# A change to a kernel

A Trainium2 kernel in raw Bass. Each change is traced through the code before it is run; then its result is given, and at the end why.

## The inputs

From the reference program:

~~~python
D_MODEL = 1024
BATCH = 1
SEQ = 512
DEPTH = 2
N_A_LAYERS = DEPTH // 2
N_B_LAYERS = DEPTH - N_A_LAYERS
Q_BLOCK = 128
NEG_INF = -1e30
NORM_EPS = 1e-6
NSA_HEADS = 16
NSA_GROUPS = 4
NSA_HPG = NSA_HEADS // NSA_GROUPS
NSA_DH = 64
CMP_BLOCK = 32
CMP_STRIDE = 16
CMP_HIDDEN = 256
SLC_BLOCK = 64
SLC_TOP = 16
WINDOW = 512
FORCE_SCORE = 1e4
NSA_IN_WIDTH = NSA_HEADS * NSA_DH + 6 * NSA_GROUPS * NSA_DH + 3 * NSA_HEADS
MLA_HEADS = 8
QK_NOPE = 128
QK_ROPE = 64
MLA_V = 128
Q_LORA = 384
KV_LORA = 256
ROPE_THETA = 10000.0
FFN_HIDDEN = -(-8 * D_MODEL // (3 * 256)) * 256
_gather_bg = jax.vmap(jax.vmap(lambda src, idx: src[idx]))
N_MIXERS = 2
N_GDN_LAYERS = (DEPTH + N_MIXERS - 1) // N_MIXERS
N_GLA_LAYERS = DEPTH // N_MIXERS
CHUNK = 64
CONV_K = 4
GDN_HEADS = 8
GDN_DK = 128
GDN_DV = 256
GDN_KEY = GDN_HEADS * GDN_DK
GDN_VAL = GDN_HEADS * GDN_DV
GDN_QKV = 2 * GDN_KEY + GDN_VAL
GDN_IN = GDN_QKV + GDN_VAL + 2 * GDN_HEADS
GLA_HEADS = 4
GLA_DK = 128
GLA_DV = 256
def setup_inputs(seed=0):
    out = dict(first_inputs(seed))
    for name, value in second_inputs(seed + 1).items():
        if name != "x":
            out[name + "_2"] = value
    return out
def setup_inputs(seed=0):
    import zlib
    import numpy as np
    out = dict(_drawn_inputs(seed))
    spreads = {}
    factors = {'a_attn_norm': 3.999,
     'a_q_norm': 8.0,
     'a_kcmp_norm': 8.0,
     'a_kslc_norm': 8.0,
     'a_kwin_norm': 8.0,
     'a_cmp_pos_k': 8.0,
     'a_cmp_pos_v': 5.612,
     'a_cmp_k_b1': 8.0,
     'a_cmp_v_b1': 8.0,
     'kv_norm': 8.0,
     'kv_c_norm': 8.0,
     'kv_k_norm': 8.0,
     'b_attn_norm': 8.0,
     'b_q_a_norm': 8.0,
     'b_q_norm': 8.0,
     'gdn_norm_w_2': 8.0,
     'gla_b_gk_2': 6.682,
     'gla_norm_w_2': 8.0}
    for name, (base, spread) in spreads.items():
        noise = np.random.default_rng([zlib.crc32(name.encode()), seed]).standard_normal(out[name].shape)
        drawn = base * np.exp(spread * noise) if base else spread * noise
        out[name] = jnp.asarray(drawn.astype(out[name].dtype))
    for name, factor in factors.items():
        out[name] = (out[name] * factor).astype(out[name].dtype)
    return out
~~~

## The kernel

This version passes the check below. Parts that the changes do not touch are left out, as marked.

~~~python
from contextlib import ExitStack
import numpy as np
import concourse.bass as bass
from concourse import mybir
P = 128
F32, F32R = mybir.dt.float32, mybir.dt.float32r
ALU = mybir.AluOpType
ACT = mybir.ActivationFunctionType
AX_X = mybir.AxisListType.X
T = 512
D = 1024
TT = T // P
DC = D // P
BIG = 3e32
HEADS, GROUPS, DH = 16, 4, 64
# ... lines 16 to 23 left out
FFN = 2816
FC = FFN // P
GDN_HEADS, GDN_DK, GDN_DV = 8, 128, 256
GLA_HEADS, GLA_DK, GLA_DV, GLA_RANK = 4, 128, 256, 16
NORM_EPS, LN_EPS, RMS_EPS, L2_EPS = 1e-6, 1e-5, 1e-6, 1e-6
DEEP_ALPHA = 4.0 ** 0.25
TILES = 16
PANEL = TILES * P
SLOTS = 4
VEC = {}
def vec_layout():
    at = 0
# ... lines 36 to 51 left out
    def begin(self, i, per, first=0):
# ... lines 53 to 63 left out
        self.done = [0] * SLOTS
# ... lines 65 to 71 left out
def build_in(nc, io, ctx):
    def sb(name, *shape):
        return ctx.enter_context(nc.sbuf_tensor(name + "_sb", [P, *shape], F32))
    def sb_parts(name, *shape):
        with nc.sbuf_tensor(name + "_sb", [P, *shape], F32) as plain:
            pass
        return plain, ctx.enter_context(nc.sbuf_tensor(name + "_parts", [P, *shape], F32R))
    half = [""]
    sems = {}
    def S(name):
        if name not in sems:
            sems[name] = nc.alloc_semaphore(name + half[0])
        return sems[name]
    xT = sb("xT", DC, T)
    hT, h_hi = sb_parts("hT", DC, T)
    ring, lo_ring = zip(*[sb_parts(f"panel{s}", TILES, P) for s in range(SLOTS)])
    vec = sb("vec", NVEC)
    ident = sb("ident", P)
# ... lines 90 to 96 left out
    hi_ring = [ctx.enter_context(nc.sbuf_tensor(f"panel{s}_upper", [P, TILES, P], F32R)) for s in range(SLOTS)]
# ... lines 98 to 101 left out
    ps = ctx.enter_context(nc.psum_tensor("ps", [P, 8, 512], F32))
    carved = [0]
    def fresh(at=0):
# ... lines 105 to 107 left out
        at = carved[0]
# ... lines 109 to 130 left out
    landed = [nc.alloc_semaphore(f"panel{s}_landed") for s in range(SLOTS)]
    used = [nc.alloc_semaphore(f"panel{s}_used") for s in range(SLOTS)]
    split = [nc.alloc_semaphore(f"panel{s}_split") for s in range(SLOTS)]
    sp_panels, pe_panels, pe_splits, act_panels, dve_panels = [Panels() for _ in range(5)]
    def load_panel(sp, slot, src, tiles, i=0):
        sp.wait_ge(used[slot], sp_panels.done[slot] + i + 1)
        sp.dma_start(ring[slot][:, 0:tiles, :], src).then_inc(landed[slot], 16)
    def panel_ready(pe, slot, i=0):
        pe.wait_ge(landed[slot], (i + pe_panels.done[slot] + 1) * 16)
        return ring[slot]
    def panel_done(eng, panels, slot, i=0):
# ... lines 142 to 146 left out
    def high(out, src):
        return nc.vector.tensor_copy(out, src)
    def low(out, src, hi, engine=nc.vector):
        return engine.tensor_tensor(out, src, hi.bitcast(F32), ALU.subtract)
# ... lines 151 to 155 left out
    def split_panel(dve, link, slot, i=0):
        dve.wait_ge(landed[slot], (i + dve_panels.done[slot] + 1) * 16)
        link(high(hi_ring[slot][:, :, :], ring[slot][:, :, :]))
        low(lo_ring[slot][:, :, :], ring[slot][:, :, :], hi_ring[slot][:, :, :]).then_inc(split[slot], 1)
    def split_ready(pe, slot, i=0):
# ... lines 161 to 173 left out
    NPAIR = HEADS // 2
    NB = 3
    NJ = CMP_BLOCK
# ... lines 177 to 192 left out
    gates = take(TT, 3 * HEADS)
# ... lines 194 to 200 left out
    kcmp_st = take(P)
    kc_sum, q_gain = take(1), take(1)
    n_eps, n_rstd, n_r = take(TT), take(TT), take(TT)
    n_ss = [take(TT, GROUPS) for _ in range(2)]
    n_inv = [take(TT, GROUPS) for _ in range(2)]
    psum, pmin = [take(4) for _ in range(NB)], [take(4) for _ in range(NB)]
    prob = [take(2, T) for _ in range(NB)]
    pT = [take(2, T) for _ in range(2)]
    n_staging = [prob[n // 2][:, n % 2, :] for n in range(4)]
    n_sqs = [prob[2][:, n, :] for n in range(2)]
# ... lines 211 to 216 left out
    PAIR_STEPS = len(STEP_PIECES)
    STEPS = NPAIR * PAIR_STEPS
    PIECE = 2 * P
# ... lines 220 to 242 left out
        before = [u for u in range(w) if TURNS[u][2] == TURNS[w][2]]
# ... lines 244 to 279 left out
    def pair_step(v):
        pair, rest = divmod(v, PAIR_STEPS)
        pieces, at = [], 0
        for t, br in STEP_PIECES[rest]:
            pieces.append((t, br, at, (t + 1) * P))
            at += (t + 1) * P
        assert at == T
        return pair, pieces
    def ops_before(v):
        return sum(2 * len(STEP_PIECES[u % PAIR_STEPS]) for u in range(v))
# ... lines 290 to 296 left out
        first = flat2(ring[0][:, :, :])
# ... lines 298 to 327 left out
    def pe_nsa(pe):
# ... lines 329 to 331 left out
        def turned(last):
            last.then_inc(S("n_turn"), 1)
# ... lines 334 to 342 left out
        def unit(p, hb):
            slot, i = nsa_slot(p)
            if hb == 0:
                pe.wait_ge(split[slot], pe_splits.done[slot] + sum(q % SLOTS == slot and not N_W1 <= q < N_Q1 for q in range(1, p + 1)))
# ... lines 347 to 356 left out
                pe.wait_ge(S("n_v_saved"), TT + 2 * hb + 2)
            elif p == N_Q[2]:
# ... lines 359 to 367 stand in the diff
                    cols = slice(k * KV_COLS, (k + 1) * KV_COLS)
                    last = mm3(ps[:, N_BANK[p] + hb, unit_cols(t)], x, (w_hi[:, cols], w_lo[:, cols]), k == 0, k == DC - 1)
            last.then_inc(used[slot] if hb else S("n_unit"), 1)
        def turn_keys(p, t):
            await_staged(pe, (p, t))
            await_turn_bank(pe, (p, t))
            for g in range(GROUPS):
                last = nc.tensor.transpose(ps[:, turn_bank((p, t)), tok(g)], staging_of((p, t))[:, tok(g)], ident[:])
            turned(last)
# ... lines 377 to 391 left out
        def compressed_keys():
# ... lines 393 to 408 stand in the diff
            await_turn_read(pe, (N_Q[g], 1))
# ... lines 410 to 415 left out
            turned(last)
# ... lines 417 to 429 left out
        await_turn_bank(pe, "gates")
        for t in range(TT):
            last = nc.tensor.transpose(ps[:, turn_bank("gates"), t * 48:(t + 1) * 48], gate_rows[:, tok(t)], ident[0:3 * HEADS, 0:3 * HEADS])
# ... lines 433 to 478 left out
        def scores(v):
            pair, pieces = pair_step(v)
# ... lines 481 to 485 left out
            else:
                pe.wait_ge(S("n_biased"), ops_before(v - 1))
            for t, br, at, n in pieces:
                for c in range(0, n, PIECE):
                    end = min(c + PIECE, n)
                    for ab in range(2):
                        r = head_rows(ab)
# ... lines 493 to 507 stand in the diff
            if v % PAIR_STEPS == 0:
# ... lines 509 to 514 left out
                rows = slice(pair % 2 * 2 * NJ, (pair % 2 + 1) * 2 * NJ)
                if pair % 2 == 0:
                    await_turn_read(pe, ("pc", pair // 2))
# ... lines 518 to 523 stand in the diff
                        of = br * KV_COLS + pair // 2 * DH
                        last = mm(ps[head_rows(ab), bank, tok(t)], vtok[:, kt, of:of + DH], pT[v % 2][:, ab, at + kt * P:at + (kt + 1) * P],
                                  start=False, stop=br == 1 and kt == t, skip_group_check=True)
            last.then_inc(S("n_valued"), 1)
# ... lines 528 to 559 left out
        for q in range(4):
            p = N_OUT + q
            slot = nsa_slot(p)[0]
            pe.wait_ge(split[slot], pe_splits.done[slot] + sum(o % SLOTS == slot and not N_W1 <= o < N_Q1 for o in range(1, p + 1)))
# ... lines 564 to 577 left out
    def act_nsa(act):
# ... lines 579 to 582 left out
        def upper(p):
            slot, i = nsa_slot(p)
            act.wait_ge(landed[slot], (act_panels.done[slot] + i + 1) * 16)
            nc.scalar.copy(hi_ring[slot][:, :, :], ring[slot][:, :, :]).then_inc(S("n_upper"), 1)
# ... lines 587 to 604 left out
        def save_keys(p, t):
            await_turned(act, (p, t))
            br = p - N_KSL
            nc.scalar.activation(kT[:, br * GROUPS:(br + 1) * GROUPS, tok(t)], ps[:, turn_bank((p, t)), :].rearrange("p (g n) -> p g n", g=GROUPS),
                                 ACT.Copy, scale=V(("kslc_norm", "kwin_norm")[br])).then_inc(S("n_read_a"), 1)
        def save_values(p, t):
            await_unit(act, act_panels, p, t // 2)
            br = p - N_VSL
# ... lines 613 to 628 left out
        def save_pc(g):
            await_turned(act, ("pc", g))
            nc.scalar.copy(pcT[:, g, :], ps[:, turn_bank(("pc", g)), :]).then_inc(S("n_read_a"), 1)
# ... lines 632 to 635 left out
        nc.scalar.copy(flat2(gate_hi[:, :, :]), gate_w).then_inc(S("n_gate_upper"), 1)
# ... lines 637 to 639 left out
        nc.scalar.copy(gate_rows, ps[0:3 * HEADS, turn_bank("gate_rows"), :]).then_inc(S("n_read_a"), 1)
# ... lines 641 to 643 left out
        nc.scalar.activation(n_rstd, n_rstd, ACT.Sqrt).then_inc(S("n_rstd"), 1)
# ... lines 645 to 647 left out
        await_turned(act, "gates")
# ... lines 649 to 681 left out
        square(N_Q0, 1)
        std(N_Q0)
# ... lines 684 to 695 stand in the diff
        square(N_Q[1], 1)
        std(N_Q[1])
# ... lines 698 to 703 left out
        def exps(v):
            pair, pieces = pair_step(v)
            k = 0
            for t, br, at, n in pieces:
                for ab in range(2):
                    act.wait_ge(S("n_biased"), ops_before(v) + k + 1)
                    nc.scalar.activation(prob[v % NB][:, ab, at:at + n], prob[v % NB][:, ab, at:at + n], ACT.Exp, bias=pmin[v % NB][:, k:k + 1],
# ... lines 711 to 720 stand in the diff
        square(N_Q[3], 0)
        exps(0)
# ... lines 723 to 727 left out
        for v in range(STEPS):
            if 2 <= v < STEPS - 1:
# ... lines 730 to 745 left out
    def dve_nsa(dve, link):
        first, first_hi, first_lo = [flat2(r[0][:, :, :]) for r in (ring, hi_ring, lo_ring)]
        for k in range(DC):
            if k % 2 == 0:
                n = k // 2
                cols = slice(n * 2 * KV_COLS, (n + 1) * 2 * KV_COLS)
                if n == 3:
                    dve.wait_ge(landed[0], 16)
# ... lines 754 to 756 left out
                low(first_lo[:, cols], first[:, cols], first_hi[:, cols]).then_inc(S("n_piece_split"), 1)
# ... lines 758 to 762 left out
        def lower(p):
            slot, i = nsa_slot(p)
            dve.wait_ge(S("n_upper"), uppers.index(p) + 1)
            low(lo_ring[slot][:, :, :], ring[slot][:, :, :], hi_ring[slot][:, :, :]).then_inc(split[slot], 1)
        dve.wait_ge(S("n_gate_upper"), 1)
        low(flat2(gate_lo[:, :, :]), gate_w, flat2(gate_hi[:, :, :])).then_inc(S("n_gate_split"), 1)
# ... lines 769 to 833 left out
        def head_bias(pair, ab):
            slope = float(np.float32(2.0 ** (-8.0 * (2 * pair + ab + 1) / HEADS)))
            nc.vector.tensor_scalar(bias_of(pair)[ab], alibi, slope, None, ALU.mult).then_inc(S("n_head_bias"), 1)
# ... lines 837 to 858 left out
        await_turn_read(dve, "gates")
# ... lines 860 to 877 left out
        stage_queries(N_Q0, 0)
        stage_queries(N_Q0, 1)
# ... lines 880 to 901 stand in the diff
        stage_queries(N_Q[1], 0)
        stage_queries(N_Q[1], 1)
# ... lines 904 to 916 left out
        def biased(v):
            pair, pieces = pair_step(v)
# ... lines 919 to 922 left out
            if v >= NB:
                dve.wait_ge(S("n_turned"), v - NB + 1)
            wait_apart(dve, "n_scores", v + 1)
            k = 0
            for t, br, at, n in pieces:
                for ab in range(2):
                    nc.vector.tensor_tensor_reduce(out=prob[v % NB][:, ab, at:at + n], in0=ps[:, 2 * (v % 2) + ab, at:at + n], in1=bias_of(pair)[ab][:, T - n:T],
# ... lines 930 to 965 stand in the diff
        biased(2)
# ... lines 967 to 977 stand in the diff
                cmp_weights(2)
# ... lines 979 to 995 left out
    def pool_nsa(pool):
        def lower(p):
            slot, i = nsa_slot(p)
            wait_apart(pool, "n_upper", uppers.index(p) + 1)
            low(lo_ring[slot][:, :, :], ring[slot][:, :, :], hi_ring[slot][:, :, :], nc.gpsimd).then_inc(split[slot], 1)
        for p in (N_KW, N_VSL, N_VW, N_Q0):
# ... lines 1002 to 1007 stand in the diff
    X11, X21, X22, U1, T2, T3, T4 = range(7)
    def wide(pair):
        return [flat2(part[:, :, :]) for part in pair]
    def piece(pair, n):
        return [part[:, n * KQ * HT:(n + 1) * KQ * HT].rearrange("p (k t) -> p k t", k=KQ) for part in pair]
# ... lines 1013 to 1036 left out
    def act_parts(f, n):
        hi, lo = [flat2(part[f][(X11, X21)[n // 2]]) for part in (x_high, x_low)]
# ... lines 1039 to 1103 left out
        slot = gu_slot(f, b)
# ... lines 1105 to 1134 left out
        slot = gu_slot(f, b)
# ... lines 1136 to 1168 left out
    def pe_ffn(pe, f):
# ... lines 1170 to 1184 left out
        def product(b, name, x, bank, begins):
# ... lines 1186 to 1189 left out
            for k in range(KQ):
                rows = slice(k * P, (k + 1) * P)
# ... lines 1192 to 1278 left out
    def act_ffn(act, f):
# ... lines 1280 to 1285 left out
        def raise_w(b, *names):
            for name in names:
# ... lines 1288 to 1293 left out
                plain, _, hi = weights(f, name, b)
# ... lines 1295 to 1348 left out
    def dve_ffn(dve, link, f, ahead=False):
# ... lines 1350 to 1530 left out
    MH, MP = MLA_HEADS, MLA_HEADS // 2
# ... lines 1532 to 1604 left out
        hi, lo = o_parts(h // 2)
        return hi[:, h % 2, :], lo[:, h % 2, :]
    def m_step(v):
        pair, t = divmod(v, TT)
# ... lines 1609 to 1797 left out
    def act_mla(act):
        def upper(p):
            slot, i = mla_slot(p)
            act.wait_ge(landed[slot], (act_panels.done[slot] + i + 1) * 16)
            hi, w = flat2(hi_ring[slot][:, :, :]), flat2(ring[slot][:, :, :])
            for cols, gain in mla_pieces(p):
                last = nc.scalar.activation(hi[:, cols], w[:, cols], ACT.Copy, scale=gain)
            last.then_inc(S("m_upper"), 1)
# ... lines 1806 to 1898 left out
        def turned(v):
            pair, t, n = m_step(v)
            act.wait_ge(S("m_prob_turned"), v + 1)
            if v >= 2:
                act.wait_ge(S("m_valued"), v - 1)
            nc.scalar.copy(mpT[v % 2][:, :, 0:n], ps[:, 4:6, 0:n]).then_inc(S("m_pT"), 1)
# ... lines 1905 to 1908 left out
        def upper_out(n):
# ... lines 1910 to 1912 left out
            rows = slice(n % 4 * 4, n % 4 * 4 + 4)
# ... lines 1914 to 1926 left out
        at = q_inv[:, :, b * TT:(b + 1) * TT]
        nc.scalar.activation(at, at, ACT.Sqrt).then_inc(S("m_q_std"), 1)
    def dve_mla_tail(dve, link):
        def lower(p):
            slot, i = mla_slot(p)
            dve.wait_ge(S("m_upper"), p + 1)
            hi, lo, w = [flat2(r[slot][:, :, :]) for r in (hi_ring, lo_ring, ring)]
# ... lines 1934 to 1940 left out
    def dve_mla(dve, link, lower):
# ... lines 1942 to 2029 left out
        for n in range(QR_FIRST, Q_FIRST):
# ... lines 2031 to 2036 left out
            out, turned = [at.rearrange("p (h d) -> p h d", h=MH) for at in (staging[m % 4], rope_b)]
# ... lines 2038 to 2082 left out
        def weighted(v):
            pair, t, n = m_step(v)
            dve.wait_ge(S("m_exp"), v + 1)
            link(nc.vector.reciprocal(msum[v % 3], msum[v % 3]))
            for ab in range(2):
                last = nc.vector.tensor_scalar(mprob[v % 3][:, ab, 0:n], mprob[v % 3][:, ab, 0:n], msum[v % 3][:, ab:ab + 1], None, ALU.mult)
            last.then_inc(S("m_weighted"), 1)
        def lower_o(v):
            pair, t, n = m_step(v)
            hi, lo = o_parts(pair)
            dve.wait_ge(S("m_o_upper"), v + 1)
            low(lo[:, :, tokens(t)], ps[:, 6 + v % 2, 0:SPAN].rearrange("p (h n) -> p h n", h=2), hi[:, :, tokens(t)]).then_inc(S("m_o_split"), 1)
        def lower_out(n):
# ... lines 2096 to 2102 stand in the diff
        biased(0)
        save(5 * TT + 2)
# ... lines 2105 to 2107 left out
        for v in range(M_STEPS):
            weighted(v)
# ... lines 2110 to 2138 left out
    GH = GDN_HEADS
    LEVELS = 7
    NCOL = 5
# ... lines 2142 to 2148 left out
    ba_w = take(DC, 2 * GH)
    cols = take(GH, NCOL * TT)
    ba = take(TT, 2 * GH)
# ... lines 2152 to 2176 left out
    BA_ROWS = 4 * GH
    ba_parts = take(DC, BA_ROWS, parts=True)[1]
    ba_rows = vnew_rows[0:BA_ROWS, :]
    ba_pairs = state[0:BA_ROWS, 0:2 * GH]
    PROJ_BANK = 1
# ... lines 2182 to 2189 left out
    BETA, GC, KDEC, LAST, G = range(NCOL)
    YT_BANK = (7, 0)
    def o_tile(t, last=False):
# ... lines 2193 to 2202 left out
    def sp_gdn_early(sp):
        gdn_projections(sp, 0)
        sp.dma_start(arena[:, gdn_first:gdn_first + n_gdn_const], io["c_gdn"]).then_inc(S("gdn_const_landed"), 16)
# ... lines 2206 to 2221 stand in the diff
        for k in range(DC - 1):
            pe.wait_ge(S("ffn_x_split"), after("ffn1", "x_split", DC + k + 1))
            mm3(ps[:, PROJ_BANK, :], (w_hi[:, k, :], w_lo[:, k, :]), (h_hi[:, k, :], h_lo[:, k, :]), k == 0, False)
    def gdn_passed(*counts):
        for panels in counts:
            panels.passed([GOUT], GH - 1)
            panels.passed([s for s in range(SLOTS) if s != GOUT], GH)
            panels.passed([LAST_OUT])
    def sp_gdn(sp):
        def output(h, slot, n):
            load_panel(sp, slot, io["gdn_out_w"][bass.ds(h, 1), :, :].rearrange("a p n -> p (a n)"), TILES, n)
        with sp.Fori(0, GH - 1) as i:
            gdn_projections(sp, i + 1)
            output(i, GOUT, i)
        output(GH - 1, LAST_OUT, GH)
# ... lines 2237 to 2243 stand in the diff
            last.then_inc(S("g_ba_rows"), 1)
        def turn_beta_alpha():
            pe.wait_ge(S("g_ba_saved"), 1)
            for t in range(TT):
                last = mm(ps[:, 0, t * 16:t * 16 + 16], ba_rows[:, t * P:(t + 1) * P], ba_pairs, start=True, stop=True)
# ... lines 2249 to 2256 left out
        def project(h, c, k0, k1, first=False, gated=False):
            slot, bank = c // 2 + 1, PROJ_BANK + c % 2
            if k0 == 0:
                if gated and c < 2:
                    pe.wait_ge(S("g_gate"), c + 1)
                elif c < 2 and not first:
                    pe.wait_ge(S("g_added"), (h - 1) * DC + DC - 1 + c)
                if c >= 2:
                    pe.wait_ge(S("g_conv"), h * 4 + c - 1)
            w_hi, w_lo = split_ready(pe, slot, h) if k0 == 0 and c % 2 == 0 else (hi_ring[slot], lo_ring[slot])
            for k in range(k0, k1):
                last = mm3(ps[:, bank, :], (w_hi[:, c % 2 * DC + k, :], w_lo[:, c % 2 * DC + k, :]), (h_hi[:, k, :], h_lo[:, k, :]),
                           k == 0, k == DC - 1)
            if k1 == DC:
                last.then_inc(used[slot] if c % 2 else S("g_proj"), 1)
        def project_gate(h, t, k0=0, k1=DC):
            pair = t // 2
            if t % 2 == 0 and k0 == 0:
                pe.wait_ge(S("g_conv"), h * 4 + 3 + pair)
            if t == 0 and k0 == 0:
                split_ready(pe, 3, h)
            w_hi, w_lo = [w[:, :, :].rearrange("p (k c) n -> p k (c n)", k=DC) for w in (hi_ring[3], lo_ring[3])]
            tok = slice(t * P, (t + 1) * P)
            for k in range(k0, k1):
                last = mm3(ps[:, gate_bank(h, pair), t % 2 * GDN_DV:(t % 2 + 1) * GDN_DV], (h_hi[:, k, tok], h_lo[:, k, tok]), (w_hi[:, k, :], w_lo[:, k, :]),
                           k == 0, k == DC - 1)
            if t % 2 and k1 == DC:
                last.then_inc(used[3] if pair else S("g_projg"), 1)
# ... lines 2285 to 2287 left out
        def key_products(h, bank):
            pe.wait_ge(S("g_silu"), h * 4 + 2)
# ... lines 2290 to 2298 left out
        def output_side(n, a):
            cols = slice(a * 2 * P, (a + 1) * 2 * P)
            w_hi, w_lo = split_ready(pe, LAST_OUT, GH) if n == 0 and a == 0 else (hi_ring[LAST_OUT], lo_ring[LAST_OUT])
            if a == 0:
                pe.wait_ge(S("g_added"), GH * DC)
            for e in range(VC):
                pe.wait_ge(S("g_ysplit"), (GH - 1) * VC + a * VC + e + 1)
# ... lines 2306 to 2325 left out
        def output(p, n0, n1, slot=GOUT):
# ... lines 2327 to 2337 left out
        def chain(i, p, h):
            def first_fill(part):
# ... lines 2340 to 2346 stand in the diff
                if h is None:
                    start = 8 + 4 * (place - 1) - max(0, place - 8)
# ... lines 2349 to 2355 stand in the diff
                    c, half = divmod(place - 4, 2)
                    project(h, c, half * DC // 2, (half + 1) * DC // 2, gated=p is None)
            def turn_v():
                pe.wait_ge(S("g_silu"), i * 4 + 4)
                for t in range(TT):
                    for c in range(VC):
                        at = (t % 2) * GDN_DV + c * P
                        last = nc.tensor.transpose(ps[:, 4 + t // 2, at:at + P], conv[2 + c][:, t * P:(t + 1) * P], ident[:])
# ... lines 2364 to 2467 left out
            for t in range(TT):
                pe.wait_ge(S("g_yset"), i * TT + (t // 2 * 2 + 2 if h is None else t + 1))
                for e in range(VC):
                    last = nc.tensor.transpose(y_turned(e, t // 2)[:, t % 2 * P:(t % 2 + 1) * P] if h is None else ps[:, YT_BANK[e], t * P:(t + 1) * P],
                                               y[:, t, e * P:(e + 1) * P], ident[:])
                if h is None and t == 1:
                    last.then_inc(S("g_yT"), 1)
            last.then_inc(S("g_yT"), 1)
            if h is not None:
# ... lines 2477 to 2491 stand in the diff
        chain(0, None, 1)
        with pe.Fori(1, GH - 1) as i:
            chain(i, i - 1, i + 1)
        chain(GH - 1, GH - 2, None)
# ... lines 2496 to 2498 left out
        output(GH - 1, 2, DC, LAST_OUT)
        gdn_passed(pe_panels, pe_splits)
    def col_all(kind):
        return cols[:, :, :].rearrange("p h (k t) -> p k t h", k=NCOL)[:, kind, :, :]
    def act_gdn(act):
        def convolved(h, n):
            act.wait_ge(S("g_conv"), h * 4 + n + 1)
            nc.scalar.activation(conv[n], conv[n], ACT.Silu).then_inc(S("g_silu"), 1)
        def gate(h, pair):
            if pair:
                panel_done(act, act_panels, 3, h)
# ... lines 2510 to 2512 left out
        def upper(slot, h):
            act.wait_ge(landed[slot], (h + act_panels.done[slot] + 1) * 16)
            nc.scalar.copy(flat2(hi_ring[slot][:, :, :]), flat2(ring[slot][:, :, :])).then_inc(S(f"g_high{slot}"), 1)
        def scale_x():
            for c in range(DC):
# ... lines 2518 to 2524 stand in the diff
            nc.scalar.activation(g_n2, g_rs[:, TT:2 * TT], ACT.Ln).then_inc(S("g_ln"), 1)
# ... lines 2526 to 2531 left out
        def chain(i, h, first=False):
# ... lines 2533 to 2548 left out
            for l in range(2, LEVELS):
                r = halves[0] if l == LEVELS - 1 else slice(0, P)
                act.wait_ge(S("g_xt"), i * (LEVELS - 2) + l - 1)
                nc.scalar.copy(Xh[r, :, :], ps[r, 3, 0:TT * HALF].rearrange("p (t c) -> p t c", t=TT)).then_inc(S("g_x"), 1)
                if first and l < 4:
                    gate(i, l - 2)
                if h is not None:
# ... lines 2556 to 2559 left out
                    if l == 4:
                        act.wait_ge(landed[GOUT], (i + act_panels.done[GOUT] + 1) * 16)
# ... lines 2562 to 2564 left out
                elif l == 3:
                    act.wait_ge(landed[LAST_OUT], (GH + act_panels.done[LAST_OUT] + 1) * 16)
# ... lines 2567 to 2578 left out
            def root(a):
                act.wait_ge(S("g_ovar"), i + a + 1)
                nc.scalar.activation(o_rs[:, 2 * a:2 * a + 2], o_rs[:, 2 * a:2 * a + 2], ACT.Sqrt).then_inc(S("g_ostd"), 1)
# ... lines 2582 to 2585 left out
            for t in range(TT):
                act.wait_ge(S("g_o"), i * TT + t + 1)
                nc.scalar.activation(y[:, t, :], o_tile(t, h is None), ACT.Square, accum_out=o_ss[:, t:t + 1]).then_inc(S("g_osum"), 1)
# ... lines 2589 to 2592 left out
            if h is None:
# ... lines 2594 to 2597 left out
                act.wait_ge(landed[1], (act_panels.done[1] + GH + 1) * 16)
                nc.scalar.copy(flat2(hi_ring[1][:, :, :]), flat2(ring[1][:, :, :])).then_inc(S("l_first_upper"), 1)
                return
            act.wait_ge(S("g_ovar"), i + 1)
            nc.scalar.activation(o_rs, o_rs, ACT.Sqrt).then_inc(S("g_ostd"), 1)
            act.wait_ge(S("g_yT"), i + 1)
            for e in range(VC):
                nc.scalar.activation(y_hi[:, e, :], ps[:, YT_BANK[e], :], ACT.Copy, scale=V("gdn_norm", e)).then_inc(S("g_yupper"), 1)
# ... lines 2606 to 2625 stand in the diff
        chain(0, 1, first=True)
        with act.Fori(1, GH - 1) as i:
            chain(i, i + 1)
        chain(GH - 1, None)
        gdn_passed(act_panels)
    def dve_gdn(dve, link):
        def lower(slot, h):
            dve.wait_ge(S(f"g_high{slot}"), h)
            low(lo_ring[slot][:, :, :], ring[slot][:, :, :], hi_ring[slot][:, :, :]).then_inc(split[slot], 1)
        def lower_out(h, slot, e):
            dve.wait_ge(S("g_out_upper"), h * 2 + e + 1)
            dve_out_lower(slice(e * DC, (e + 1) * DC), e, slot).then_inc(split[slot] if e else S("g_out_lower"), 1)
# ... lines 2638 to 2641 left out
        def conv_taps(h):
            if not isinstance(h, int) or h:
                dve.wait_ge(S("g_conv"), h * 4)
            link(nc.vector.tensor_copy(hconv[:, :, :].rearrange("p a b -> p (a b)"), vec[:, bass.ds(h * 16 + VEC["conv"][0], 16)]))
        def convolve(h, n):
            if n % 2:
                panel_done(dve, dve_panels, n // 2 + 1, h)
            else:
                dve.wait_ge(S("g_proj"), h * 2 + n // 2 + 1)
            src = ps[:, PROJ_BANK + n % 2, :]
            link(nc.vector.tensor_scalar(conv[n], src, hconv[:, n, 3:4], None, ALU.mult))
            for back in range(1, 4):
                last = nc.vector.scalar_tensor_tensor(conv[n][:, back:T], src[:, 0:T - back], hconv[:, n, 3 - back:4 - back], conv[n][:, back:T], ALU.mult, ALU.add)
                if back < 3:
                    link(last)
            last.then_inc(S("g_conv"), 1)
# ... lines 2658 to 2690 left out
        first, second = halves
        def add(p, n, slot=GOUT, nth=None):
# ... lines 2693 to 2698 left out
        def chain(i, p, h):
# ... lines 2700 to 2812 left out
            link(nc.vector.reciprocal(o_rs, o_rs))
# ... lines 2814 to 2816 left out
            log_decays(h)
            for e in range(VC):
# ... lines 2819 to 2834 stand in the diff
        link(nc.vector.tensor_scalar(z_n[:, :, :], z_a[:, :, :], -1.0, None, ALU.mult))
        nc.vector.tensor_tensor(z_n[:, :, :], z_a[:, :, :], z_n[:, :, :], ALU.min).then_inc(S("g_z"), 1)
        dve.wait_ge(S("g_zl"), 1)
        link(nc.vector.scalar_tensor_tensor(z_n[:, :, :], z_a[:, :, :], 0.0, z_l[:, :, :], ALU.max, ALU.add))
        dve.wait_ge(S("g_ze"), 2)
# ... lines 2840 to 2845 stand in the diff
        dve.wait_ge(S("g_cum"), 1)
        link(nc.vector.tensor_copy(col_all(GC), ps[:, 5, 0:TT * GH].rearrange("p (t h) -> p t h", t=TT)))
        nc.vector.tensor_tensor(col_all(KDEC), ps[:, 7, 0:TT * GH].rearrange("p (t h) -> p t h", t=TT), col_all(GC), ALU.subtract).then_inc(S("g_cum_cols"), 1)
        convolve(0, 2)
        dve.wait_ge(S("g_col_exp"), 2)
# ... lines 2851 to 2867 left out
    def act_ln(act, j, bias, added, base, parts=None):
        for c in range(DC):
            act.wait_ge(S(added), base + c + 1)
            nc.scalar.activation(hT[:, c, :], xT[:, c, :], ACT.Square).then_inc(S("ln_squared"), 1)
        act.wait_ge(S("ln_var"), j + 1)
        nc.scalar.activation(ln_std, ln_std, ACT.Sqrt).then_inc(S("ln_std"), 1)
# ... lines 2874 to 2899 left out
    def act_out_means(act, slot):
        for e in range(2):
            rows = slice(e * DC, (e + 1) * DC)
# ... lines 2903 to 2913 left out
    def act_out_upper(act, j, slot, done):
        for e in range(2):
            rows = slice(e * DC, (e + 1) * DC)
# ... lines 2917 to 2930 left out
    def dve_ln(dve, link, j, gain, bias=None, parts=None, halves_of=None, meanwhile=None):
# ... lines 2932 to 2999 left out
    def turned(e, a):
        return ps[:, ((3, 4), (5, 7))[a][e], 0:2 * P]
# ... lines 3002 to 3023 left out
    def pe_gla(pe):
# ... lines 3025 to 3048 left out
        def project(h, c, k0, k1):
            if k0 == 0:
                if h == 1:
                    pe.wait_ge(S("l_gate"), c + 1)
                else:
                    pe.wait_ge(S("l_added"), (h - 2) * DC + DC - 1 + c)
            w_hi, w_lo = split_ready(pe, 1, h) if k0 == 0 and c == 0 else (hi_ring[1], lo_ring[1])
            for k in range(k0, k1):
                last = mm3(ps[:, PROJ_BANK + c, :], (w_hi[:, c * DC + k, :], w_lo[:, c * DC + k, :]), (h_hi[:, k, :], h_lo[:, k, :]), k == 0, k == DC - 1)
            if k1 == DC:
                last.then_inc(used[1] if c else S("l_proj"), 1)
        def by_tokens(slot, h, t, bank=PROJ_BANK, k0=0, k1=DC):
# ... lines 3061 to 3073 left out
        def project_gate(h, t):
            if t % 2 == 0:
                pe.wait_ge(S("l_v"), h * 2 + t // 2 + 1)
            last = by_tokens(3, h, t)
            if t % 2:
                last.then_inc(used[3] if t == TT - 1 else S("l_projg"), 1)
# ... lines 3080 to 3210 left out
    def act_gla(act):
        def save_q(h, first=False):
# ... lines 3213 to 3219 left out
        def upper(slot, h):
            act.wait_ge(landed[slot], (h + act_panels.done[slot] + 1) * 16)
            nc.scalar.copy(flat2(hi_ring[slot][:, :, :]), flat2(ring[slot][:, :, :])).then_inc(S(f"l_high{slot}"), 1)
# ... lines 3223 to 3236 left out
        def gate(h, pair, function=ACT.Silu, bank=PROJ_BANK):
# ... lines 3238 to 3335 left out
        save_q(0, first=True)
# ... lines 3337 to 3346 left out
    def dve_gla_first(dve, c):
        dve.wait_ge(S("l_first_upper"), 1)
        rows = slice(c * DC, (c + 1) * DC)
# ... lines 3350 to 3364 left out
        for at in (head0, others):
# ... lines 3366 to 3536 left out
    with nc.Block() as block:
# ... lines 3538 to 3545 left out
        def _(act):
            act.dma_start(vec[:, :], io["vec"]).then_inc(S("vec_landed"), 16)
            act.dma_start(ident[:, :], io["c_ident"]).then_inc(S("const_landed"), 16)
# ... lines 3549 to 3556 left out
        def _(dve):
# ... lines 3558 to 3569 left out
            lower_x(DC - 1)
# ... lines 3571 to 3577 stand in the diff
            pool_mla(pool)
        @block.tensor
# ... lines 3580 to 3635 left out
def constants():
# ... lines 3637 to 3655 left out
    before = p[:, None] <= p[None, :]
    levels, pairs = [], []
    for l in range(7):
        b = 1 << l
        low = (p[:, None] // (2 * b) == p[None, :] // (2 * b)) & (p[:, None] // b % 2 == 1) & (p[None, :] // b % 2 == 0)
# ... lines 3661 to 3669 left out
def pack(a):
# ... lines 3671 to 3673 left out
    part = lambda n: tile_rows(w[:, 1024 + 256 * n:1024 + 256 * n + 256]).reshape(P, PANEL)
# ... lines 3675 to 3683 left out
    for l in range(2):
        gu, down = a["ffn_w_gate_up"][l], a["ffn_w_down"][l]
        gate, up = [proj_panels(np.ascontiguousarray(m)).reshape(-1, P, 2, DC * P) for m in (gu[:, :FFN], gu[:, FFN:])]
        gate, up = [m.transpose(0, 2, 1, 3).reshape(FC, P, DC * P) for m in (gate, up)]
# ... lines 3688 to 3706 left out
    for h in range(GDN_HEADS):
        key, v, gate = h * P, 2048 + h * GDN_DV, 4096 + h * GDN_DV
# ... lines 3709 to 3719 left out
    for h in range(GLA_HEADS):
        v, gate = 1024 + h * GLA_DV, 2048 + h * GLA_DV
# ... lines 3722 to 3756 left out
~~~

## The check

Each version is built for the chip and then run in the instruction-level simulator with its race detector on. The run must end, and the outputs must be finite and agree with the reference within bounds. A version can fail by a data race, a semaphore race, a deadlock, NaN or inf, wrong values, a read of memory that it has not written, or a refusal by the build. The simulator fills memory that was never written with NaN and refuses most reads of bytes that still belong to an earlier tile.

## Change 1, to the kernel above

~~~diff
--- before.py
+++ after.py
@@ -359,9 +359,9 @@
                 await_staged(pe, (N_Q0, hb))
             elif p == N_Q[3]:
                 if hb == 0:
-                    pe.wait_ge(S("n_kcmp_staged"), 1)
+                    pe.wait_ge(S("n_kcmp_vector"), 2)
                 if hb:
-                    pe.wait_ge(S("n_vbd"), 1)
+                    pe.wait_ge(S("n_kcmp_vector"), 3)
             for t in range(2 * hb, 2 * hb + 2):
                 for k in range(DC):
                     x = (h_hi[:, k, tok(t)], h_lo[:, k, tok(t)])
@@ -393,16 +393,16 @@
             pe.wait_ge(S("n_gelu"), HIDC)
             for h in range(HIDC):
                 last = mm(ps[:, 4, PIECE:PIECE + P], hidden[:, h, :], cmp_w2k[:, h, :], start=h == 0, stop=h == HIDC - 1)
-            last.then_inc(S("n_kcmp"), 1)
+            last.then_inc(S("n_kcmp_product"), 1)
         def compressed_values():
             pe.wait_ge(S("n_gelu"), 2 * HIDC)
-            pe.wait_ge(S("n_kcmp_staged"), 1)
+            pe.wait_ge(S("n_kcmp_vector"), 2)
             for g in range(GROUPS):
                 for h in range(HIDC):
                     last = mm(ps[:, 5, PIECE + g * DH:PIECE + (g + 1) * DH], hidden_v[h][:, tok(g)], cmp_w2v[:, h, :], start=h == 0, stop=h == HIDC - 1)
-            last.then_inc(S("n_vcmp"), 1)
+            last.then_inc(S("n_kcmp_product"), 1)
         def turn_kcmp():
-            pe.wait_ge(S("n_kcmp_staged"), 1)
+            pe.wait_ge(S("n_kcmp_vector"), 2)
             await_turn_bank(pe, "kcmp")
             turned(nc.tensor.transpose(ps[:, turn_bank("kcmp"), 0:P], kcmp_st, ident[:]))
         def cmp_scores(g):
@@ -493,15 +493,15 @@
                         last = mm(ps[:, 2 * (v % 2) + ab, at + c:at + end], qT[r, pair, tok(t)], kT[r, br * GROUPS + pair // 2, c:end], start=True, stop=True)
             last.then_inc(S("n_scores"), 1)
         def turn(v):
-            pe.wait_ge(S("n_weighted"), v + 1)
             if v == 0:
                 await_staged(pe, (N_Q[3], 1))
-            else:
-                pe.wait_ge(S("n_pT"), v)
             for ab in range(2):
+                pe.wait_ge(S("n_weighted"), 2 * v + ab + 1)
+                if v:
+                    pe.wait_ge(S(("n_pT", "n_pT_odd")[ab]), v)
                 for tile in range(TT):
                     last = nc.tensor.transpose(ps[:, 4 + ab, tok(tile)], prob[v % NB][:, ab, tok(tile)], ident[:])
-            last.then_inc(S("n_turned"), 1)
+                last.then_inc(S(("n_turned_even", "n_turned")[ab]), 1)
         def values(v):
             pair, pieces = pair_step(v)
             bank = 6 + pair % 2
@@ -518,6 +518,7 @@
                 g = pair // 2
                 mm(ps[:, bank, :], flat2(vbd[:, 2 * g:2 * g + 2, :])[rows, :], pcT[rows, g, :], start=True, stop=False, skip_group_check=True)
             pe.wait_ge(S("n_pT"), v + 1)
+            pe.wait_ge(S("n_pT_odd"), v + 1)
             for t, br, at, n in pieces:
                 for kt in range(t + 1):
                     for ab in range(2):
@@ -684,12 +685,12 @@
         gelu(0)
         gelu(1)
         upper(N_Q[1])
-        act.wait_ge(S("n_kcmp"), 1)
-        nc.scalar.activation(n_sqs[1][:, 0:DH], ps[:, 4, PIECE:PIECE + DH], ACT.Square, accum_out=kc_sum).then_inc(S("n_kcmp_summed"), 1)
+        act.wait_ge(S("n_kcmp_product"), 1)
+        nc.scalar.activation(n_sqs[1][:, 0:DH], ps[:, 4, PIECE:PIECE + DH], ACT.Square, accum_out=kc_sum).then_inc(S("n_kcmp_scalar"), 1)
         gelu(2)
         gelu(3)
-        act.wait_ge(S("n_kcmp_var"), 1)
-        nc.scalar.activation(kc_sum, kc_sum, ACT.Sqrt).then_inc(S("n_kcmp_std"), 1)
+        act.wait_ge(S("n_kcmp_vector"), 1)
+        nc.scalar.activation(kc_sum, kc_sum, ACT.Sqrt).then_inc(S("n_kcmp_scalar"), 1)
         upper(N_Q[2])
         upper(N_Q[3])
         square(N_Q[1], 0)
@@ -711,10 +712,10 @@
                                          scale=-1.0, accum_out=psum[v % NB][:, k:k + 1]).then_inc(S("n_exp"), 1)
                     k += 1
         def turned(v):
-            act.wait_ge(S("n_turned"), v + 1)
+            act.wait_ge(S("n_turned_even"), v + 1)
             if v >= 2:
                 act.wait_ge(S("n_valued"), v - 1)
-            nc.scalar.copy(pT[v % 2][:, :, :], ps[:, 4:6, :]).then_inc(S("n_pT"), 1)
+            nc.scalar.copy(pT[v % 2][:, 0, :], ps[:, 4, :]).then_inc(S("n_pT"), 1)
         def upper_o(pair):
             act.wait_ge(S("n_valued"), (pair + 1) * PAIR_STEPS)
             nc.scalar.copy(h_hi[:, pair, :], ps[:, 6 + pair % 2, :]).then_inc(S("n_o_upper"), 1)
@@ -880,22 +881,22 @@
         lower(N_Q[1])
         save_queries(N_Q0, 0)
         save_queries(N_Q0, 1)
-        dve.wait_ge(S("n_kcmp_summed"), 1)
-        nc.vector.tensor_scalar(kc_sum, kc_sum, 1.0 / DH, NORM_EPS, ALU.mult, ALU.add).then_inc(S("n_kcmp_var"), 1)
-        dve.wait_ge(S("n_kcmp_std"), 1)
+        dve.wait_ge(S("n_kcmp_scalar"), 1)
+        nc.vector.tensor_scalar(kc_sum, kc_sum, 1.0 / DH, NORM_EPS, ALU.mult, ALU.add).then_inc(S("n_kcmp_vector"), 1)
+        dve.wait_ge(S("n_kcmp_scalar"), 2)
         link(nc.vector.reciprocal(kc_sum, kc_sum))
-        nc.vector.tensor_scalar(kcmp_st, ps[:, 4, PIECE:PIECE + P], kc_sum, None, ALU.mult).then_inc(S("n_kcmp_staged"), 1)
+        nc.vector.tensor_scalar(kcmp_st, ps[:, 4, PIECE:PIECE + P], kc_sum, None, ALU.mult).then_inc(S("n_kcmp_vector"), 1)
         await_turned(dve, "kcmp")
         by_group = lambda out: out[:, :, :].rearrange("p (g a) d -> p g a d", a=2)
         for half in range(2):
             last = nc.vector.tensor_scalar(by_group(kbd)[:, :, half, :], ps[:, turn_bank("kcmp"), 0:P].rearrange("p (g j) -> p g j", g=GROUPS),
                                            V("kcmp_norm"), mask_k[:, half:half + 1], ALU.mult, ALU.mult)
         last.then_inc(S("n_read_d"), 1)
-        dve.wait_ge(S("n_vcmp"), 1)
+        dve.wait_ge(S("n_kcmp_product"), 2)
         for half in range(2):
             last = nc.vector.tensor_scalar(by_group(vbd)[:, :, half, :], ps[:, 5, PIECE:PIECE + KV_COLS].rearrange("p (g d) -> p g d", g=GROUPS),
                                            mask_v[:, half:half + 1], None, ALU.mult)
-        last.then_inc(S("n_vbd"), 1)
+        last.then_inc(S("n_kcmp_vector"), 1)
         cmp_bias(0)
         normed(N_Q[1])
         inverse(N_Q[1])
@@ -930,36 +931,24 @@
                                                    scale=1.0, scalar=3e38, op0=ALU.add, op1=ALU.min,
                                                    accum_out=pmin[v % NB][:, k:k + 1]).then_inc(S("n_biased"), 1)
                     k += 1
-        def weighted(v):
-            pair, pieces = pair_step(v)
-            b = v % NB
-            dve.wait_ge(S("n_exp"), ops_before(v + 1))
-            sums = psum[b][:, 0:2 * len(pieces)]
-            nc.vector.reciprocal(sums, sums).then_inc(S("n_inv"), 1)
-            dve.wait_ge(S("n_inv"), v + 1)
-            k = 0
-            for t, br, at, n in pieces:
-                for ab in range(2):
-                    gate = (2 * pair + ab) * 3 + 1 + br
-                    last = nc.vector.tensor_scalar(prob[b][:, ab, at:at + n], prob[b][:, ab, at:at + n], psum[b][:, k:k + 1], gates[:, t, gate:gate + 1],
-                                                   ALU.mult, ALU.mult)
-                    k += 1
-            last.then_inc(S("n_weighted"), 1)
+        def turned(v):
+            dve.wait_ge(S("n_turned"), v + 1)
+            if v >= 2:
+                dve.wait_ge(S("n_valued"), v - 1)
+            nc.vector.tensor_copy(pT[v % 2][:, 1, :], ps[:, 5, :]).then_inc(S("n_pT_odd"), 1)
         def lower_out(n):
             slot, i = nsa_slot(N_OUT + n // 4)
             dve.wait_ge(S("n_upper"), uppers.index(N_OUT + n // 4) + 1)
             rows = slice(n % 4 * 4, n % 4 * 4 + 4)
-            low(lo_ring[slot][:, rows, :], ring[slot][:, rows, :], hi_ring[slot][:, rows, :]).then_inc(split[slot] if n % 4 == 3 else S("n_out_lower"), 1)
+            low(lo_ring[slot][:, rows, :], ring[slot][:, rows, :], hi_ring[slot][:, rows, :]).then_inc(split[slot] if n % 4 == 3 else S("out_lower"), 1)
         def lower_o(pair):
             dve.wait_ge(S("n_o_upper"), pair + 1)
             low(h_lo[:, pair, :], ps[:, 6 + pair % 2, :], h_hi[:, pair, :]).then_inc(S("n_o_split"), 1)
         biased(0)
         biased(1)
         reduce(N_Q[3], 0)
-        weighted(0)
         reduce(N_Q[3], 1)
         variance(N_Q[3])
-        weighted(1)
         inverse(N_Q[3])
         stage_queries(N_Q[3], 0)
         stage_queries(N_Q[3], 1)
@@ -967,11 +956,11 @@
         cmp_bias(2)
         save_queries(N_Q[3], 0)
         save_queries(N_Q[3], 1)
+        turned(0)
         for v in range(1, STEPS):
-            if v > 1:
-                weighted(v)
             if v + 2 < STEPS:
                 biased(v + 2)
+            turned(v)
             if v % PAIR_STEPS == 2 and v > 2:
                 lower_o(v // PAIR_STEPS - 1)
             if v == 1:
@@ -1002,6 +991,18 @@
             lower(p)
         for p in N_Q[2:]:
             lower(p)
+        def weighted(v):
+            pair, pieces = pair_step(v)
+            b = v % NB
+            pool.wait_ge(S("n_exp"), ops_before(v + 1))
+            for ab in range(2):
+                for k, (t, br, at, n) in enumerate(pieces):
+                    gate = (2 * pair + ab) * 3 + 1 + br
+                    last = nc.gpsimd.tensor_scalar(prob[b][:, ab, at:at + n], prob[b][:, ab, at:at + n], psum[b][:, 2 * k + ab:2 * k + ab + 1],
+                                                   gates[:, t, gate:gate + 1], ALU.divide, ALU.mult)
+                last.then_inc(S("n_weighted"), 1)
+        for v in range(STEPS):
+            weighted(v)
     fresh(AFTER_SPLIT)
     KQ, HT = DC // 2, T // 2
     BLOCK_COLS = KQ * P
@@ -2096,7 +2097,7 @@
             slot, i = mla_slot(P_OUT + n // 4)
             dve.wait_ge(S("m_out_upper"), n + 1)
             rows = slice(n % 4 * 4, n % 4 * 4 + 4)
-            low(lo_ring[slot][:, rows, :], ring[slot][:, rows, :], hi_ring[slot][:, rows, :]).then_inc(split[slot] if n % 4 == 3 else S("m_out_lower"), 1)
+            low(lo_ring[slot][:, rows, :], ring[slot][:, rows, :], hi_ring[slot][:, rows, :]).then_inc(split[slot] if n % 4 == 3 else S("out_lower"), 1)
         save(5 * TT)
         save(5 * TT + 1)
         query_squares(UNITS_M - 1)
@@ -2206,16 +2207,28 @@
         sp.dma_start(ba_w[:, :, :], io["gdn_ba_w"]).then_inc(S("gdn_const_landed"), 16)
         sp.wait_ge(S("gdn_const_landed"), 32)
     def act_gdn_early(act):
+        def upper(slot):
+            act.wait_ge(landed[slot], (act_panels.done[slot] + 1) * 16)
+            nc.scalar.copy(hi_ring[slot][:, :, :], ring[slot][:, :, :]).then_inc(S("g_early_upper"), 1)
+        upper(2)
         for c in range(DC):
             act.wait_ge(S("ffn_added"), after("ffn1", "added", c + 1))
             nc.scalar.copy(h_hi[:, c, :], xT[:, c, :]).then_inc(S("g_x_upper"), 1)
-    def dve_gdn_early(dve):
+        upper(3)
+    def dve_gdn_early(dve, link):
+        dve.wait_ge(S("g_early_upper"), 1)
+        low(lo_ring[2][:, :, :], ring[2][:, :, :], hi_ring[2][:, :, :]).then_inc(split[2], 1)
         for c in range(DC + 1):
             if c < DC:
                 dve_ffn_add(dve, "ffn1", c)
             if c:
                 dve.wait_ge(S("g_x_upper"), c)
                 low(h_lo[:, c - 1, :], xT[:, c - 1, :], h_hi[:, c - 1, :]).then_inc(S("ffn_x_split"), 1)
+        dve.wait_ge(S("gdn_const_landed"), 32)
+        w, hi, lo = ba_w[:, :, :], ba_parts[:, :, 0:2 * GH], ba_parts[:, :, 2 * GH:BA_ROWS]
+        link(high(hi, w))
+        low(lo, w, hi)
+        link(nc.vector.tensor_tensor(ba_pairs, ident[0:BA_ROWS, 0:2 * GH], ident[0:BA_ROWS, 2 * GH:BA_ROWS], ALU.add))
     def pe_gdn_early(pe):
         w_hi, w_lo = split_ready(pe, 1, 0)
         pe.wait_ge(S("ffn_added"), after("ffn1", "added", PROJ_BANK + 1))
@@ -2237,7 +2250,6 @@
         gdn_passed(sp_panels)
     def pe_gdn(pe):
         def beta_alpha():
-            pe.wait_ge(S("g_ba_split"), 1)
             for k in range(DC):
                 mm(ps[0:BA_ROWS, 0, :], ba_parts[:, k, :], h_hi[:, k, :], start=k == 0, stop=False)
                 last = mm(ps[0:BA_ROWS, 0, :], ba_parts[:, k, :], h_lo[:, k, :], start=False, stop=k == DC - 1)
@@ -2340,7 +2352,7 @@
                 if h is None:
                     output_part(p, *((0, 5), (5, 8))[part])
                 elif p is None:
-                    project_gate(i, 0, part * DC // 2, (part + 1) * DC // 2)
+                    project_gate(i, *((0, 0, DC), (1, 0, DC // 2))[part])
                 else:
                     output(p, part, part + 1)
             def fill(place):
@@ -2349,7 +2361,7 @@
                     output_part(p, start, start + (4 if place < 8 else 3))
                 elif place < 4:
                     if p is None:
-                        project_gate(i, place)
+                        project_gate(i, place, DC // 2 if place == 1 else 0, DC)
                     else:
                         output(p, 2 * place, 2 * place + 2)
                 else:
@@ -2477,15 +2489,15 @@
                 project_gate(h, 2)
                 project_gate(h, 3)
         project(0, 0, DC - 1, DC, first=True)
-        project(0, 1, 0, DC, first=True)
         beta_alpha()
-        project(0, 2, 0, DC // 2, first=True)
+        project(0, 1, 0, DC // 2, first=True)
         turn_beta_alpha()
+        project(0, 1, DC // 2, DC, first=True)
+        project(0, 2, 0, DC, first=True)
         q_sums(0)
         key_products(0, 3)
         cumulate()
         pe_ln_mean(pe, 0, GDN_MEAN_BANK)
-        project(0, 2, DC // 2, DC, first=True)
         project(0, 3, 0, DC, first=True)
         pe.wait_ge(S("ln_mean_saved"), 1)
         row_decays(0)
@@ -2518,7 +2530,7 @@
                 act.wait_ge(S("ln_centred"), c + 1)
                 nc.scalar.activation(xT[:, c, :], xT[:, c, :], ACT.Copy, scale=DEEP_ALPHA).then_inc(S("g_xscaled"), 1)
         def squares(h):
-            act.wait_ge(S("g_silu"), h * 4 + 2)
+            act.wait_ge(S("g_silu"), h * 4 + 1)
             nc.scalar.activation(q_sq, conv[0], ACT.Square).then_inc(S("g_sq"), 1)
         def norms(h):
             act.wait_ge(S("g_var"), h * 2 + 2)
@@ -2606,20 +2618,20 @@
             decays(h)
             gate(h, 0)
             gate(h, 1)
+        convolved(0, 0)
         act.wait_ge(S("g_ba_rows"), 1)
         nc.scalar.copy(ba_rows, ps[0:BA_ROWS, 0, :]).then_inc(S("g_ba_saved"), 1)
-        convolved(0, 0)
-        convolved(0, 1)
         squares(0)
         act.wait_ge(S("g_z"), 1)
         nc.scalar.activation(z_e[:, :, :], z_n[:, :, :], ACT.Exp).then_inc(S("g_ze"), 1)
         nc.scalar.activation(exp_a[:, :], V("a_log", 0, GH), ACT.Exp).then_inc(S("g_ze"), 1)
         act.wait_ge(S("g_ze"), 1)
         nc.scalar.activation(z_l[:, :, :], z_e[:, :, :], ACT.Ln, bias=1.0).then_inc(S("g_zl"), 1)
+        nc.scalar.activation(col_all(BETA), ba[:, :, 0:GH], ACT.Sigmoid).then_inc(S("g_col_exp"), 1)
+        convolved(0, 1)
         norms(0)
         act.wait_ge(S("g_cum_cols"), 1)
         nc.scalar.activation(col_all(LAST), ps[:, 7, 0:TT * GH].rearrange("p (t h) -> p t h", t=TT), ACT.Exp).then_inc(S("g_col_exp"), 1)
-        nc.scalar.activation(col_all(BETA), ba[:, :, 0:GH], ACT.Sigmoid).then_inc(S("g_col_exp"), 1)
         convolved(0, 2)
         act_mean(act, 0, GDN_MEAN_BANK)
         decays(0)
@@ -2819,16 +2831,10 @@
                 dve.wait_ge(S("g_yupper"), i * VC + e + 1)
                 nc.vector.scalar_tensor_tensor(y_lo[:, e, :], ps[:, YT_BANK[e], :], V("gdn_norm", e), y_hi[:, e, :].bitcast(F32), ALU.mult, ALU.subtract)\
                     .then_inc(S("g_ysplit"), 1)
-        w, hi, lo = ba_w[:, :, :], ba_parts[:, :, 0:2 * GH], ba_parts[:, :, 2 * GH:BA_ROWS]
-        link(high(hi, w))
-        low(lo, w, hi)
-        nc.vector.tensor_tensor(ba_pairs, ident[0:BA_ROWS, 0:2 * GH], ident[0:BA_ROWS, 2 * GH:BA_ROWS], ALU.add).then_inc(S("g_ba_split"), 1)
-        split_panel(dve, link, 2, 0)
+        conv_taps(0)
+        convolve(0, 0)
+        low(lo_ring[3][:, :, :], ring[3][:, :, :], hi_ring[3][:, :, :]).then_inc(split[3], 1)
         link(nc.vector.memset(U[second, :, first], 0.0))
-        conv_taps(0)
-        split_panel(dve, link, 3, 0)
-        convolve(0, 0)
-        convolve(0, 1)
         dve.wait_ge(S("g_ba"), 1)
         link(nc.vector.tensor_copy(ba[:, :, :], ps[:, 0, 0:TT * 2 * GH].rearrange("p (t n) -> p t n", t=TT)))
         link(nc.vector.tensor_tensor(z_a[:, :, :], ba[:, :, GH:2 * GH], over_tiles(V("dt_bias", 0, GH)), ALU.add))
@@ -2840,6 +2846,7 @@
         nc.vector.scalar_tensor_tensor(z_e[:, :, :], z_n[:, :, :], -1.0, over_tiles(exp_a[:, :]), ALU.mult, ALU.mult).then_inc(S("g_g"), 1)
         dve.wait_ge(S("g_g"), 1)
         nc.vector.tensor_copy(col_all(G), z_e[:, :, :])
+        convolve(0, 1)
         q_variances(0)
         key_diagonal(0, 3)
         k_variances(0)
@@ -3571,7 +3578,7 @@
             lower(2)
             dve_mla(dve, link, lower)
             dve_ffn(dve, link, "ffn1", ahead=True)
-            dve_gdn_early(dve)
+            dve_gdn_early(dve, link)
         @block.gpsimd
         def _(pool):
             pool_nsa(pool)
~~~

### Trace

1. The hunks in order.
- `unit`, `compressed_keys`, `compressed_values`, `turn_kcmp`: six compressed-key semaphores become `n_kcmp_vector`, `n_kcmp_product`, `n_kcmp_scalar`.
- `turn`/`values`: per-half waits and increments, banks 4 and 5, `n_turned_even`, `n_pT_odd`.
- ScalarE: the renames; `turned` copies bank 4 only.
- VectorE: the renames; `weighted` and `n_inv` go; a new `turned` copies bank 5; `out_lower`.
- GpSimd: a new `weighted` on `prob`, `psum`, `gates`, with divide.
- MLA `lower_out`: `out_lower`.
- GDN early: panels 2 and 3 raised by ScalarE, `lo_ring[2]` and `ba_parts` by VectorE.
- PE GDN: `g_ba_split` wait removed, projections reordered, gate t=1 halved instead of t=0.
- ScalarE GDN: `squares` waits one less, Sigmoid and `convolved(0, 1)` move.
- VectorE GDN: new order, `low(lo_ring[3]...)` with no wait of its own; caller passes `link`.

2. Merged semaphores. `n_kcmp_vector` gets three increments, all VectorE: variance (1), staged (2), vbd (3). `n_kcmp_scalar` gets two from ScalarE: square, sqrt. `n_kcmp_product` gets two from PE. Can a second increment arrive before a wait for the first is meant to pass? The sqrt follows `wait_ge(S("n_kcmp_vector"), 1)`, which follows VectorE's scalar wait of 1. PE's second product follows vector 2, which follows scalar 2, which ScalarE issues after its product wait of 1. Each has one writer engine, and the thresholds 1, 2, 3 match old names. Closed.

3. `out_lower` is incremented only by VectorE in NSA and MLA, and no printed line waits on it or on the old names. Seven names enter and eleven leave, so the semaphore count shrinks.

4. Softmax weighting, v=0. Pool waits `n_exp >= ops_before(1)`. With two pieces there are four operations; ab=0 uses psum columns 0 and 2, ab=1 uses 1 and 3. ScalarE's `k` runs piece outer, ab inner, so 2k+ab is the same column. Dividing by the sum then multiplying by the gate equals the old reciprocal product. All operands are SBUF, which GpSimd can reach, and `psum` is a `take` array, not PSUM. The Trainium skill does not say whether the Pool's tensor_scalar accepts divide; that remains a small risk.

5. Does a Pool increment on the last piece cover earlier pieces? The Trainium skill's GPSIMD page says completion needs all eight cores, and each core works through its own partitions in order. The last piece complete on every core implies the earlier ones. No instruction here reads another core's partitions.

6. Are `gates` ordered before Pool? They come after the "gates" turn on ScalarE or VectorE, before `exps(0)` or `biased(0)`. `n_exp` follows `n_biased`, so both writers are covered.

7. Buffer reuse at v=3: `biased(3)` writes `prob[0]` after `n_turned >= 1`. That increment sits on ab=1's last transpose of turn(0), which waited `n_weighted >= 2`. PE matmuls complete in program order, so ab=0's read is covered too, as are Pool's reads of `psum[0]` and ScalarE's of `pmin[0]`. At the final v the thresholds are 2v+1 and 2v+2, and Pool supplies 2*STEPS in all.

8. Banks 4 and 5. turn(v) ab=0 waits `n_pT >= v`, ab=1 waits `n_pT_odd >= v`; each reader waits for its own bank's transposes. The engines are on different banks, so no collision. `pT[v % 2]` is overwritten only after `n_valued >= v-1`, i.e. values(v-2). values(v) waits for both copies. At v=0 the `await_staged` wait still stands before either transpose.

9. Can VectorE deadlock? It now runs biased(v+2) before turned(v). biased(4) needs scores(4) and turn(1); scores(4) needs biased(2). If PE placed values(v) before scores(v+2), values would wait on turned(v) behind biased(v+2), a cycle. The PE step loop is left out. `biased(2)` already stands ahead of `save_queries(N_Q[3], 0)`, and that printed order shows scores running ahead, though it does not prove the loop. ScalarE turned(v) behind exps(v+1) needs only biased(v+1). No printed cycle.

10. GDN early. VectorE waits `g_early_upper >= 1` before its ffn1 adds; ScalarE waits `landed[2]`, whose load waits `used[2]`. That could cycle only if PE's last slot 2 panel waited on an ffn1 add. PE's printed wait on `ffn_added` is in `pe_gdn_early`, after the FFN. The FFN lines are left out. Overwriting `hi_ring[2]` is safe, because the landing implies PE released the slot.

11. In `dve_gdn`, `low(lo_ring[3]...)` reads `ring[3]` and `hi_ring[3]`, yet VectorE waited only `g_early_upper` 1, and `upper(3)` gives 2. convolve(0, 0) waits `g_proj` 1, which does not follow `upper(3)`. Is this a race? The last call in the printed VectorE body is `dve_gdn_early(dve, link)`, directly followed by `@block.gpsimd`. So `dve_gdn` runs in a later block, which fits `half[0]` and the wait for constants ending `sp_gdn_early`. A block end that joins the engines orders ScalarE's copy, which itself waited `landed[3]`. The lines opening the later block are left out; no race is shown.

12. The same boundary covers `ba_parts` and `ba_pairs` for `beta_alpha`, whose wait is gone. Their writer waits `gdn_const_landed` 32, both DMAs in full, and `link` separates `high` from `low`. VectorE has finished all ffn1 adds by then, so FFN readers of that arena have finished as far as printed.

13. GDN start. PE: project(0,0), beta_alpha, half of project(0,1), turn (needs `g_ba_saved`). ScalarE does convolved(0,0) first, needing `g_conv` 1 from convolve(0,0), needing `g_proj` 1: available. VectorE then takes ba, z, and convolve(0,1), which waits `used[1]`; PE releases it without waiting for VectorE. project(0,2) waits `g_conv` 1. ScalarE's convolved(0,1) waits `g_conv` 2, after its `g_ze` and `g_zl` increments. key_products waits `g_silu` 2. No cycle. `g_col_exp` still totals 2 before VectorE's wait.

14. `squares` at h*4+1 reads only conv[0], the first silu. Gate halves: t=0 gets k 0..8, t=1 gets 0..4 then 4..8 at place 1; the release still fires at k1 == DC. t=0's sum is complete before t=1's start clears the bank's bits, and its data stay.

15. Nothing printed fails. The riskiest new access is the unwaited read of `hi_ring[3]` in `dve_gdn`, closed by the block boundary after `dve_gdn_early(dve, link)`. The residue is the unseen PE step order and divide on GpSimd. The forecast is a pass.

Verdict before the run: it passes the check (chance of passing: 75 in 100).

### Result

The version was refused by the build.

~~~text
AssertionError: tensor_scalar on nc.gpsimd: op0=divide and op1=mult must each be one of bypass, add, subtract, mult, max, min, is_equal, is_gt, is_ge, is_le, is_lt, the Pool engine's TENSOR_SCALAR op set (neuron-cc: NCC_IXCG966 "Instruction engine check failed (Pool)"; a bit-vector op pair is a Vector-engine-only form there, NCC_IBIR766). not_equal and the bit-vector ops run on nc.vector.tensor_scalar; divide, pow, mod and abs_max on neither engine's tensor_scalar
  line 3582, in build_in: @block.gpsimd
  line 3584, in _: pool_nsa(pool)
  line 1005, in pool_nsa: weighted(v)
  line 1001, in weighted: last = nc.gpsimd.tensor_scalar(prob[b][:, ab, at:at + n], prob[b][:, ab, at:at + n], psum[b][:, 2 * k + ab:2 * k + ab + 1],
~~~

## Trying a fix

The build refuses `op0=divide` in the `nc.gpsimd.tensor_scalar` call of `weighted(0)`: the Pool's set has `mult` but no `divide`, and the message says VectorE's `tensor_scalar` has none either. The change set this off by writing `ALU.divide, ALU.mult` in place of VectorE's reciprocal and two multiplications. Step 4 left it open as a risk.

The repair has to supply 1/sum before Pool multiplies. VectorE's `reciprocal` over `psum[b]`, with `n_inv`, already passed in the earlier kernel, so only that returns, at the old places of `weighted`; the multiplications stay on GpSimd. Pool waits for `n_inv` at `v + 1`, which follows VectorE's wait for `ops_before(v + 1)` and so every exponential of the step. No other printed GpSimd call divides.

~~~diff
--- before.py
+++ after.py
@@ -932,4 +932,8 @@
                                                    accum_out=pmin[v % NB][:, k:k + 1]).then_inc(S("n_biased"), 1)
                     k += 1
+        def inverted(v):
+            dve.wait_ge(S("n_exp"), ops_before(v + 1))
+            sums = psum[v % NB][:, 0:2 * len(pair_step(v)[1])]
+            nc.vector.reciprocal(sums, sums).then_inc(S("n_inv"), 1)
         def turned(v):
             dve.wait_ge(S("n_turned"), v + 1)
@@ -948,6 +952,8 @@
         biased(1)
         reduce(N_Q[3], 0)
+        inverted(0)
         reduce(N_Q[3], 1)
         variance(N_Q[3])
+        inverted(1)
         inverse(N_Q[3])
         stage_queries(N_Q[3], 0)
@@ -959,4 +965,6 @@
         turned(0)
         for v in range(1, STEPS):
+            if v > 1:
+                inverted(v)
             if v + 2 < STEPS:
                 biased(v + 2)
@@ -995,10 +1003,10 @@
             pair, pieces = pair_step(v)
             b = v % NB
-            pool.wait_ge(S("n_exp"), ops_before(v + 1))
+            pool.wait_ge(S("n_inv"), v + 1)
             for ab in range(2):
                 for k, (t, br, at, n) in enumerate(pieces):
                     gate = (2 * pair + ab) * 3 + 1 + br
                     last = nc.gpsimd.tensor_scalar(prob[b][:, ab, at:at + n], prob[b][:, ab, at:at + n], psum[b][:, 2 * k + ab:2 * k + ab + 1],
-                                                   gates[:, t, gate:gate + 1], ALU.divide, ALU.mult)
+                                                   gates[:, t, gate:gate + 1], ALU.mult, ALU.mult)
                 last.then_inc(S("n_weighted"), 1)
         for v in range(STEPS):
~~~

Both Pool operations are now in the accepted set, and `n_inv` orders the inverted sums and the exponentials before them. `n_inv` returns, one more semaphore, while the change still frees three. VectorE's waits for `n_exp` stand where they stood before, so they should close no cycle. The refusal came before any simulation, so the reordered GDN start and the left-out PE loop remain untested; they are the main risk. Chance of passing: 77 in 100.

The patched version passed the check.

The run confirms the repair under the simulator, without a run on a chip: the reordered GDN start, the left-out PE loop and the merged semaphores passed in the patched version, though no hunk was tested alone. The patch cures the fault: the refused divide is gone. It gives up one part of the change, since VectorE again inverts the sums and signals `n_inv`, while both multiplications stay on GpSimd.

## Why change 1 failed

An operation's legality belongs to the engine that issues it: the build tests op0 and op1 of a `tensor_scalar` against that engine's own set before any order of events counts. The rule comes from the build's message. Before the change the lines were safe because `nc.vector.reciprocal(sums, sums)` was a separate instruction and the `tensor_scalar` after it asked only for `ALU.mult, ALU.mult`.

On a chip. The build refuses this version, so no program exists and nothing reaches a chip.

The trace in hindsight. Step 4 reached the deciding line and let it go as "a small risk". It checked the arithmetic and the memory space, then carried the operation's legality forward without weighing it. The diff itself gave a warning: it replaced a VectorE reciprocal and two multiplications by a divide and one multiplication on another engine. The other inverses printed are separate `nc.vector.reciprocal` calls. That pointed to the risk but did not prove the rule.

Step 15 named divide on GpSimd only as residue and ranked the `hi_ring[3]` read above it. Its "Nothing printed fails" is false, since the refused call is printed in the diff.

Step 1 counts six compressed-key semaphores, but seven are merged: `n_kcmp_staged`, `n_vbd`, `n_kcmp`, `n_vcmp`, `n_kcmp_summed`, `n_kcmp_var` and `n_kcmp_std`. Step 3's eleven departures already include all seven.

Step 13 says of `used[1]` that "PE releases it without waiting for VectorE". In fact `turn_beta_alpha` stands before the second half of `project(0, 1, ...)` and waits for `g_ba_saved`, which ScalarE gives only after `convolved(0, 0)` and so after VectorE's `convolve(0, 0)`. VectorE does that earlier in its order, so there is still no cycle.

Step 9's possible cycle stayed open on paper; the patched version keeps `biased(v + 2)` before `turned(v)` and passed.

To carry over. When a change moves a tensor_scalar to another engine or alters its ops, check op0 and op1 against that engine's op set before tracing semaphores. By the message, divide is in neither Pool's nor VectorE's tensor_scalar set; a VectorE reciprocal followed by a Pool mult passed.
